# A change to a kernel

A Trainium2 kernel in Tile. Each change is traced through the code before it is run; then its result is given, and at the end why.

## The inputs

From the reference program:

~~~python
D_MODEL = 2048
BATCH = 1
SEQ = 256
DEPTH = 2
CHUNK = 64
Q_BLOCK = 128
N_MIXERS = 2
CONV_WIDTH = 31
N_HEADS = 16
QK_NOPE_DIM = 128
QK_ROPE_DIM = 64
V_HEAD_DIM = 128
Q_LORA_RANK = 512
KV_LORA_RANK = 512
D_FF = 4 * D_MODEL
ROPE_THETA = 10000.0
NORM_EPS = 1e-6
LN_EPS = 1e-5
N_CONV_LAYERS = (DEPTH + 1) // 2
N_MLA_LAYERS = DEPTH // 2
kernel_name = "hybrid_conformer_conv_mla_sqrelu_trunk"
_drawn_inputs = setup_inputs
def setup_inputs(seed: int = 0) -> dict:
    key = jax.random.key(seed)
    ks = iter(jax.random.split(key, 32))
    f32 = jnp.float32
    def dense(shape, fan_in):
        return jax.random.normal(next(ks), shape, f32) * (fan_in ** -0.5)
    def gain(shape):
        return 1.0 + 0.02 * jax.random.normal(next(ks), shape, f32)
    def bias(shape):
        return 0.02 * jax.random.normal(next(ks), shape, f32)
    Nc, Nm, D = N_CONV_LAYERS, N_MLA_LAYERS, D_MODEL
    x = jax.random.normal(next(ks), (BATCH, SEQ, D), f32)
    positions = jnp.broadcast_to(jnp.arange(SEQ, dtype=jnp.int32)[None, :], (BATCH, SEQ))
    return {
        "x": x,
        "positions": positions,
        "norm_mixer_g": gain((DEPTH, D)),
        "norm_mlp_g": gain((DEPTH, D)),
        "conv_w_pw1": dense((Nc, D, 2 * D), D),
        "conv_b_pw1": bias((Nc, 2 * D)),
        "conv_w_dw": dense((Nc, CONV_WIDTH, D), CONV_WIDTH),
        "conv_b_dw": bias((Nc, D)),
        "conv_ln_g": gain((Nc, D)),
        "conv_ln_b": bias((Nc, D)),
        "conv_w_pw2": dense((Nc, D, D), D),
        "conv_b_pw2": bias((Nc, D)),
        "mla_w_in": dense((Nm, D, Q_LORA_RANK + KV_LORA_RANK + QK_ROPE_DIM), D),
        "mla_q_norm_g": gain((Nm, Q_LORA_RANK)),
        "mla_kv_norm_g": gain((Nm, KV_LORA_RANK)),
        "mla_w_q_up": dense((Nm, Q_LORA_RANK, N_HEADS * (QK_NOPE_DIM + QK_ROPE_DIM)), Q_LORA_RANK),
        "mla_w_kv_up": dense((Nm, KV_LORA_RANK, N_HEADS * (QK_NOPE_DIM + V_HEAD_DIM)), KV_LORA_RANK),
        "mla_w_o": dense((Nm, N_HEADS * V_HEAD_DIM, D), N_HEADS * V_HEAD_DIM),
        "mlp_w1": dense((DEPTH, D, D_FF), D),
        "mlp_w2": dense((DEPTH, D_FF, D), D_FF),
        "final_norm_g": gain((D,)),
    }
def setup_inputs(seed=0):
    import zlib
    import numpy as np
    out = dict(_drawn_inputs(seed))
    spreads = {}
    factors = {'norm_mixer_g': 4.019,
     'conv_b_pw1': 4.105,
     'conv_ln_g': 3.94,
     'conv_ln_b': 4.626,
     'conv_b_pw2': 2.671,
     'mla_q_norm_g': 8.0,
     'mla_kv_norm_g': 8.0,
     'final_norm_g': 2.905}
    for name, (base, spread) in spreads.items():
        noise = np.random.default_rng([zlib.crc32(name.encode()), seed]).standard_normal(out[name].shape)
        drawn = base * np.exp(spread * noise) if base else spread * noise
        out[name] = __import__('jax').numpy.asarray(drawn.astype(out[name].dtype))
    for name, factor in factors.items():
        out[name] = (out[name] * factor).astype(out[name].dtype)
    return out
~~~

## The kernel

This version passes the check below. Parts that the changes do not touch are left out, as marked.

~~~python
import math
from contextlib import ExitStack
from fractions import Fraction
import concourse.bass as bass
import concourse.tile as tile
from concourse import mybir
from concourse._compat import with_exitstack
from concourse.masks import make_identity
F32 = mybir.dt.float32
F32R = mybir.dt.float32r
BF16 = mybir.dt.bfloat16
I32 = mybir.dt.int32
# ... lines 13 to 15 left out
P = 128
D = 2048
KC = D // P
T = 2
S = T * P
FF = 4 * D
NB = 512
NNB = D // NB
W = 31
PAD = W - 1
H = 16
DN = 128
DR = 64
DV = 128
QR = 512
KR = 512
CHUNK = 64
HALVES = 2
PAD_CONST = 24
PAD_SMALL = 16
PAD_RIGHT = 48
PAD_KV = 8
# ... lines 38 to 48 stand in the diff
N_WARM_GAP = 12
N_WARM_LN = (6, 13, 7, 13)
EPS = 1e-6
LN_EPS = 1e-5
SCALE = (DN + DR) ** -0.5
NEG = -1.0e30
TWO_PI = 2.0 * math.pi
def two_pi_parts(n, bits=6):
    rest = Fraction("6.283185307179586476925286766559005768394338798750")
    parts, lsb = [], Fraction(1, 8)
    for _ in range(n):
        q = (rest // lsb) * lsb
        parts.append(float(q))
        rest -= q
        lsb /= 1 << bits
    return parts
PI_PARTS = two_pi_parts(9)
@with_exitstack
# ... lines 67 to 92 left out
):
    nc = tc.nc
    PSUM = bass.MemoryType.PSUM
    const = ctx.enter_context(tc.tile_pool(name="const", bufs=1))
    main = ctx.enter_context(tc.tile_pool(name="main", bufs=1))
    wpool = ctx.enter_context(tc.tile_pool(name="wpool", bufs=2))
    small = ctx.enter_context(tc.tile_pool(name="small", bufs=2))
    psum, psum_cx = {}, [ExitStack()]
    def repool(name, **banks):
        psum_cx[0].close()
        psum_cx[0] = ExitStack()
        for kind, n in banks.items():
            psum[kind] = psum_cx[0].enter_context(tc.tile_pool(name=kind + name, bufs=n, space=PSUM, reuse_waits="tile"))
# ... lines 106 to 108 left out
    for i, eps in enumerate((EPS, LN_EPS)):
        eps_cols[eps] = pad_const[:, i : i + 1]
        nc.vector.memset(eps_cols[eps], eps)
    small.tile([P, PAD_SMALL], F32, tag="pad_small", name="pad_small", bufs=1)
    edge = ctx.enter_context(tc.tile_pool(name="edge", bufs=1, side="right"))
# ... lines 114 to 116 left out
    def nm(s):
        uid[0] += 1
        return f"{s}_{uid[0]}"
    def acc_tile():
        return psum["acc"].tile([P, NB], F32, tag="acc", name=nm("acc"))
    def tr_tile():
        return psum["tr"].tile([P, NB], F32, tag="tr", name=nm("tr"))
    def load(srcs, nj, parts=1):
        raw = wpool.tile([P, nj, sum(src.shape[-1] for src in srcs)], F32, tag="raw", name=nm("raw"), bufs=3)
        for h in range(parts):
            js = slice(h * nj // parts, (h + 1) * nj // parts)
            at = 0
            for src in srcs:
                nc.sync.dma_start(raw[:, js, at : at + src.shape[-1]], src[:, js, :])
                at += src.shape[-1]
        return raw
    def upper_half(raw, h):
        _, nj, cols = raw.shape
        js = slice(h * nj // 2, (h + 1) * nj // 2)
        hi = wpool.tile([P, nj // 2, cols], F32R, tag="hi", name=nm("hi"), bufs=WB)
        lo = wpool.tile([P, nj // 2, cols], F32R, tag="lo", name=nm("lo"), bufs=WB)
# ... lines 138 to 144 left out
    def split(raw, eng):
        half = raw.shape[1] // 2
        parts = [split_half(raw, h, eng) for h in range(2)]
        def at_j(j):
            hi, lo = parts[j // half]
            return hi[:, j % half, :], lo[:, j % half, :]
# ... lines 151 to 153 left out
    def rows(w, k0, nk, c0, n):
        return w[k0 * P : (k0 + nk) * P, c0 : c0 + n].rearrange(
            "(j p) n -> p j n", p=P
        )
    def mm3(ps, sh, sl, mh, ml, start, stop):
        nc.tensor.matmul(ps, sh, mh, start=start, stop=False)
        nc.tensor.matmul(ps, sl, mh, start=False, stop=False)
        nc.tensor.matmul(ps, sh, ml, start=False, stop=stop)
    def hi_part(ps, hi, scale=1.0):
        nc.scalar.activation(hi, ps, AF.Copy, scale=scale)
    def lo_part(ps, hi, lo, scale=None):
        if scale is None:
            nc.vector.tensor_tensor(lo, ps, hi.bitcast(F32), op=ALU.subtract)
        else:
            nc.vector.scalar_tensor_tensor(
                out=lo, in0=ps, scalar=scale, in1=hi.bitcast(F32), op0=ALU.mult, op1=ALU.subtract
            )
    def rsqrt(ms, n, eps, name, meanwhile=None):
# ... lines 172 to 174 left out
        nc.scalar.activation(t, ms, AF.Sqrt, bias=eps_cols[eps])
        nc.vector.tensor_scalar(v, ms, scalar1=eps, scalar2=None, op0=ALU.add)
        if meanwhile is not None:
# ... lines 178 to 186 left out
    def keep_warm(src, n):
        pt = acc_tile()
        for i in range(n):
            nc.tensor.transpose(pt[:, i % 4 * P : (i % 4 + 1) * P], src, ident)
# ... lines 191 to 198 left out
    def to_T(src, k0, hi, lo, gain):
        pt = tr_tile()
        for j in range(2):
            for t in range(T):
                nc.tensor.transpose(
                    pt[:, j * S + t * P : j * S + (t + 1) * P],
                    src[:, t, (k0 + j) * P : (k0 + j + 1) * P],
                    ident,
                )
        ps = [pt[:, j * S : (j + 1) * S] for j in range(2)]
        for j in range(2):
            hi_part(ps[j], hi(k0 + j), gain[:, k0 + j : k0 + j + 1])
        for j in range(2):
            lo_part(ps[j], hi(k0 + j), lo(k0 + j), gain[:, k0 + j : k0 + j + 1])
    repool("c", acc=4, tr=1, sum=3)
# ... lines 214 to 221 left out
    def stage_rows(pool, srcs, queue):
        stage = pool.tile([P, P], F32, tag="stage", name=nm("stage"), bufs=6)
        at = 0
        for v, r in srcs:
            queue.dma_start(stage[at : at + r, :], v.rearrange("a (c p) -> (a c) p", p=P))
            at += r
        return stage
    def turn(n, stage, pt):
        nc.tensor.transpose(pt[:, :n], stage[:n, :], ident[:n, :n])
    n_vecs, n_vecs2 = (sum(r for _, r in v) for v in (vec_rows, vec_rows2))
    vecs = const.tile([P, n_vecs + n_vecs2], F32, name="vecs")
    at, cols = 0, []
    for _, r in vec_rows + vec_rows2:
        cols.append(vecs[:, at : at + r])
        at += r
    g_mix, g_mlp, b_pw1, b_dw, ln_g, ln_b, g_q, g_kv = cols
# ... lines 238 to 240 left out
    def turn_block(n, gain, raw):
        def turn_squares(a, b):
            src = xs[32 * a : 32 * a + 32, :, n * NB : (n + 1) * NB].rearrange("p t (k b i) -> p b t k i", b=4, i=32)
# ... lines 244 to 249 left out
        return [lambda a=a, b=b: turn_squares(a, b) for a in range(4) for b in range(4)] + [
            lambda j=j: parts(j) for j in range(NB // P)
        ]
    steps = []
    def step(n=1000):
        while steps and n > 0:
            n -= 1
            steps.pop(0)()
    def right_pool(name, bufs):
        xt_cx[0].close()
        xt_cx[0] = ExitStack()
        return xt_cx[0].enter_context(tc.tile_pool(name=name, bufs=bufs, side="right", reuse_waits="tile"))
    ctx.callback(lambda: xt_cx[0].close())
    def open_xt(name):
        pool = right_pool(name, 1)
        xt[:] = [
            pool.tile([P, KC // NNB, 2 * S], F32R, name=nm("xt")) for _ in range(NNB)
# ... lines 267 to 271 left out
    scratch = main.tile([P, NB], F32, name="scratch")
    xh_kt = lambda k, t: xh(k)[:, t * P : (t + 1) * P]
    xl_kt = lambda k, t: xl(k)[:, t * P : (t + 1) * P]
    def residual_stage(last, gain, r_scale=None, raw=None, by_steps=()):
        ssq = small.tile([P, T, NNB + 1], F32, tag="ssq", name=nm("ssq")) if last else None
        def columns(n, half):
            return slice(n * NB + (half or 0) * NB // 2, (n + 1) * NB - (half == 0) * NB // 2)
        def add(n, ps, t, half=None):
            sl = columns(n, half)
            if r_scale is None:
                nc.vector.tensor_tensor(xs[:, t, sl], ps[t], xs[:, t, sl], op=ALU.add)
            else:
                nc.vector.scalar_tensor_tensor(
                    out=xs[:, t, sl], in0=ps[t], scalar=r_scale[:, t : t + 1], in1=xs[:, t, sl],
                    op0=ALU.mult, op1=ALU.add,
                )
        def prepare(n, only=None, half=None):
            sl = columns(n, half)
            if last:
# ... lines 291 to 293 left out
                elif gain is not None:
                    for j in range(2):
                        to_T(xs, 4 * n + 2 * j, xh, xl, gain)
                for t in range(T) if only is None else [only]:
                    i = n + (half or 0)
# ... lines 299 to 302 left out
    def product_A(w, k_lo, nk, hi, lo, add, prepare, blocks=range(NNB), due=(), finish=None, before=None):
        due = list(due)
        for n in blocks:
            ps = [acc_tile() for _ in range(T)]
            n_end = 3 if finish is not None and n == blocks[-1] else 0
            wjs = []
            def products(u, t, to_end=True):
                for j in range(4):
                    k = 4 * u + j
                    mm3(ps[t], hi(k, t), lo(k, t), *wjs[u](j), k == 0, k == nk - 1 - 4 * (not to_end))
            for u in range(nk // 4):
                wjs.append(load_split([rows(w, k_lo + 4 * u, 4, n * NB, NB)], 4))
                if u < nk // 4 - n_end:
                    for j in range(4):
                        k = 4 * u + j
                        for t in range(T):
                            mm3(ps[t], hi(k, t), lo(k, t), *wjs[u](j), k == 0, k == nk - 1)
                while due:
# ... lines 321 to 324 left out
            if n_end:
                for t in range(T):
                    halves = t == T - 1
                    for u in range(nk // 4 - n_end, nk // 4 - halves):
                        products(u, t, not halves)
                    add(n, ps, t)
                    if not halves:
                        prepare(n, t)
                    else:
                        h = NB // 2
                        for c in range(2):
                            o = acc_tile()[:, :h]
# ... lines 337 to 343 left out
            else:
                for t in range(T):
                    add(n, ps, t)
                due.append(n)
        while due:
            prepare(due.pop(0))
    def mlp(layer, ssq, next_gain, finish=None, before=None, beside=None):
        with ExitStack() as cx:
            mp = cx.enter_context(tc.tile_pool(name=f"mp{layer}", bufs=1, reuse_waits="tile"))
# ... lines 353 to 355 left out
            turned = None if next_gain is None else mp.tile([P, NB // P, S], F32, name=nm("turned"))
            for hf in range(HALVES):
                hh, hl = [], []
                for g in range(nkh // 4):
                    ps = [acc_tile() for _ in range(4)]
                    c0 = (hf * nkh + 4 * g) * P
                    for u in range(KC // 4):
                        if u == KC // 4 - 1:
                            step()
                        wj = load_split([rows(mlp_w1[layer], 4 * u, 4, c0, NB)], 4)
                        for j in range(4):
                            k = 4 * u + j
                            wh, wl = wj(j)
                            for b in range(4):
                                bs = slice(b * P, (b + 1) * P)
                                nc.tensor.matmul(ps[b], wh[:, bs], xhl(k), start=k == 0, stop=False)
                                nc.tensor.matmul(ps[b][:, :S], wl[:, bs], xh(k), start=False, stop=k == KC - 1)
                        step(6)
                    if beside is not None and g == 2:
                        beside(mp)
                        beside = None
                    gh = mp.tile([P, 4, S], F32R, tag="gh", name=nm("gh"), bufs=nkh // 4)
                    gl = mp.tile([P, 4, S], F32R, tag="gl", name=nm("gl"), bufs=nkh // 4)
                    for b2 in range(2):
                        v = mp.tile([P, 2, S], F32, tag="v", name=nm("v"), bufs=2)
                        for b in range(2):
                            o = ps[2 * b2 + b]
# ... lines 383 to 388 left out
                    hh.append(gh)
                    hl.append(gl)
# ... lines 391 to 393 left out
                nssq, add, prepare = residual_stage(
                    hf == HALVES - 1, next_gain, r2, turned, () if turned is None else range(NNB - 1)
                )
                product_A(
# ... lines 398 to 404 left out
                    finish=(lambda t: finish(nssq, t)) if finish is not None and hf == HALVES - 1 else None,
# ... lines 406 to 408 left out
    with ExitStack() as cx:
        cv = cx.enter_context(tc.tile_pool(name="cv", bufs=1, reuse_waits="tile"))
        cv2 = cx.enter_context(tc.tile_pool(name="cv2", bufs=2, reuse_waits="tile"))
        NW = W * KC // 4
        w_dw = const.tile([P, W * KC], F32, name="w_dw")
        X_PARTS = [(0, D // 2, 3 * D // 4, D), (0, D // 2, 7 * D // 8, D)]
        X_PARTS = [list(zip(c, c[1:])) for c in X_PARTS]
# ... lines 416 to 430 left out
        def conv_load(n):
# ... lines 432 to 437 left out
            elif n < NU + KC // 2:
                raws[n] = load([rows(conv_w_pw2[0], 2 * (n - NU), 2, 0, 2 * NB)], 2)
        def conv_half(n, h):
            if n < NU + KC // 2:
                wjs[n, h] = split_half(raws[n], h, nc.gpsimd if n <= NU else nc.vector)
        def conv_split(n):
            conv_half(n, 0)
            conv_half(n, 1)
        def conv_w(n, j):
            half = raws[n].shape[1] // 2
            hi, lo = wjs[n, j // half]
            return hi[:, j % half, :], lo[:, j % half, :]
        def conv_mm(c, k0, nk=4, terms=((0, 0), (0, 1), (1, 0))):
            for k in range(k0, k0 + nk):
                w = conv_w(UC * c + k // 8, k % 8)
                for b in range(2):
                    bs = slice(b * P, (b + 1) * P)
                    for i, j in terms:
                        nc.tensor.matmul(
                            pss[c][b][:, :S], w[i][:, bs], (xh, xl)[j](k), start=k == i + j == 0,
                            stop=k == KC - 1 and i == 1,
                        )
# ... lines 460 to 466 stand in the diff
            sg = cv2.tile([P, S], F32, tag="sg", name=nm("sg"), bufs=1)
            va, ga = pss.pop(c)
            nc.scalar.activation(sg, ga[:, :S], AF.Sigmoid, bias=b_pw1[:, KC + c : KC + c + 1])
            if c in (0, KC - 1):
                nc.vector.scalar_tensor_tensor(
                    out=ub[:, PAD:], in0=va[:, :S], scalar=b_pw1[:, c : c + 1], in1=sg, op0=ALU.add, op1=ALU.mult
                )
            else:
                vb = cv2.tile([P, S], F32, tag="vb", name=nm("vb"), bufs=1)
                nc.scalar.activation(vb, va[:, :S], AF.Identity, bias=b_pw1[:, c : c + 1])
                nc.gpsimd.tensor_tensor(ub[:, PAD:], vb, sg, op=ALU.mult)
        def product(c, w, bias=None):
            pr = cv2.tile([P, S], F32, tag="tp", name=nm("tp"), bufs=W - LAST_PE - LAST_DVE + 5)
            if bias is None:
                nc.scalar.activation(pr, ubs[c][:, w : w + S], AF.Copy, scale=tap(c, w))
            else:
                nc.scalar.activation(pr, ubs[c][:, w : w + S], AF.Identity, bias=bias, scale=tap(c, w))
            return pr
        def diag(c, w):
            dg = cv2.tile([P, P], F32, tag="dg", name=nm("dg"), bufs=LAST_PE)
            nc.scalar.activation(dg, ident, AF.Copy, scale=tap(c, w))
            return dg
        dgs, last_sum = [], []
        def last_products(w0, w1):
            for w in range(w0, w1):
                nc.tensor.matmul(
# ... lines 493 to 519 stand in the diff
            )
        def dve_step(c, i):
            if i == 2:
                del left[c]
# ... lines 524 to 563 stand in the diff
            for f in fill:
                f()
        def to_tokens(c):
            if c % 2 == 0:
                cts[c // 2] = acc_tile() if c == KC - 2 else tr_tile()
            ct = cts[c // 2]
            for t in range(T):
                q = 2 * t + c % 2
                nc.tensor.transpose(
                    ct[:, q * P : (q + 1) * P], ca[:, c, t * P : (t + 1) * P], ident
                )
        def ln_stats(c):
            p, ct = c // 2, cts[c // 2]
            steps = []
            for t in range(T):
                cs = ct[:, t * S : (t + 1) * S]
                if p < KC // 2 - 2:
                    mean, m2 = stats[:, t, p, 1:2], stats[:, t, p, 2:3]
                    nc.scalar.activation(scratch[:, :S], cs, AF.Copy, scale=1.0 / S, accum_out=mean)
                    nc.scalar.activation(scratch[:, :S], cs, AF.Square, bias=mean, scale=-1.0, accum_out=m2)
                else:
                    at = 2 * p - KC // 2 + 2
                    out = stats[:, t, at : at + 2, :].rearrange("p a b -> p (a b)")
                    steps.append(lambda out=out, cs=cs: nc.vector.bn_stats(out, cs))
            return steps
        for n in range(3):
            conv_load(n)
        w_rows = []
        for i in range(4):
            w_rows.append(cv.tile([P, P], F32, tag="stage", name=nm("stage"), bufs=6))
            taps = conv_w_dw[0].rearrange("w (c p) -> (w c) p", p=P)[i * NW : (i + 1) * NW, :]
            nc.sync.dma_start(w_rows[i][:NW, :], taps)
        with tc.manual_schedule():
            warm(AF.Sqrt)
            misc = acc_tile()
            turn(n_vecs, vecs_rows, misc)
            nc.vector.tensor_copy(vecs[:, :n_vecs], misc[:, :n_vecs])
            xst = cv.tile([P, NNB, 6], F32, name="xst")
            xsq = cv.tile([P, 3], F32, name="xsq")
            xmv = cv.tile([P, 2], F32, name="xmv")
            ms0 = cv.tile([P, T], F32, name="ms0")
            for i, (c0, c1) in enumerate(X_PARTS[1]):
                nc.scalar.activation(xn[:, 1, c0:c1], xs[:, 1, c0:c1], AF.Square, accum_out=xsq[:, i : i + 1])
            for n in range(NNB):
                nc.vector.bn_stats(xst[:, n, :], xs[:, 0, n * NB : (n + 1) * NB])
# ... lines 609 to 625 stand in the diff
            for t in range(T):
                turn0(range(8, 12), t)
            busy(N_WARM[2])
            nc.vector.tensor_tensor(xsq[:, 0:1], xsq[:, 0:1], xsq[:, 1:2], op=ALU.add)
            nc.vector.bn_aggr(xmv, xst.rearrange("p a b -> p (a b)"))
            nc.vector.scalar_tensor_tensor(
                out=ms0[:, 0:1], in0=xmv[:, 0:1], scalar=xmv[:, 0:1], in1=xmv[:, 1:2], op0=ALU.mult, op1=ALU.add
            )
            nc.vector.tensor_scalar(
                ms0[:, 1:2], xsq[:, 2:3], scalar1=xsq[:, 0:1], scalar2=1.0 / D, op0=ALU.add, op1=ALU.mult
            )
            r0 = rsqrt(ms0, T, EPS, "n")
            for t in range(T):
                nc.tensor.transpose(
                    misc[:, t * P : (t + 1) * P], r0[:, t : t + 1].broadcast_to([P, P]), ident
                )
            r_row = xn[:, 0, 0:S]
            nc.vector.tensor_copy(r_row, misc[:, :S])
            conv_half(0, 0)
            pss[0] = [acc_tile() for _ in range(2)]
            for i in range(N_WARM[3]):
                nc.tensor.transpose(pss[0][1][:, :P], ident, ident)
            def scaled(*ks):
                for k in ks:
                    nc.vector.scalar_tensor_tensor(
                        out=where[k], in0=where[k], scalar=g_mix[0][:, k : k + 1], in1=r_row,
                        op0=ALU.mult, op1=ALU.mult,
                    )
# ... lines 654 to 669 stand in the diff
            upper(g[0])
            lower(g[0])
            upper(g[1])
            scaled(2)
            lower(g[1])
            scaled(3)
            conv_mm(0, 0, 2, upper_x)
# ... lines 677 to 702 stand in the diff
            for c in range(1, KC + 1):
                n = UC * c
                conv_load(n + 3)
                if c == 4:
# ... lines 707 to 717 stand in the diff
                    uppers = [upper_half(raws[NU + 1], h) for h in range(2)]
                    c = KC - 1
                    nc.vector.tensor_tensor(half(c), pcs[c][0], sides[c][0], op=ALU.add)
                    nc.vector.tensor_tensor(ca[:, c, :], last_sum[0], halves[c], op=ALU.add)
                    conv_load(n + 4)
                    break
                pss[c] = [acc_tile() for _ in range(2)]
                if c > 1:
                    conv_half(n + 1, 0)
# ... lines 727 to 748 stand in the diff
            to_tokens(KC - 2)
            to_tokens(KC - 1)
            for f in ln_stats(KC - 1):
                f()
            keep_warm(ident, N_WARM_LN[1])
            mv = small.tile([P, T, 2], F32, tag="mv", name=nm("mv"))
            for t in range(T):
                nc.vector.bn_aggr(mv[:, t, :], stats[:, t, :, :].rearrange("p a b -> p (a b)"))
            repool("m", acc=6, tr=2)
            mean, scale = (tr_tile()[:, :S] for _ in range(2))
            def spread(dst, src):
                for t in range(T):
                    nc.tensor.transpose(dst[:, t * P : (t + 1) * P], src(t).broadcast_to([P, P]), ident)
            spread(mean, lambda t: mv[:, t, 0:1])
            def ln_op(k, n, row, op):
                o = ca[:, k : k + n, :]
                row = row.rearrange("p (a n) -> p a n", a=1).broadcast_to([P, n, S])
                nc.vector.tensor_tensor(o, o, row, op=op)
# ... lines 767 to 769 left out
            spread(scale, lambda t: rl[:, t : t + 1])
            ps2 = [[acc_tile() for _ in range(T)] for _ in range(2)]
            def ln_norm(k, n=2):
                ln_op(k, n, mean, ALU.subtract)
                ln_op(k, n, scale, ALU.mult)
            def ln_swish(k, n=2):
                for j in range(k, k + n):
                    nc.scalar.activation(
                        ca[:, j, :], ca[:, j, :], AF.Silu, bias=ln_b[:, j : j + 1], scale=ln_g[:, j : j + 1]
# ... lines 779 to 786 left out
            ln_op(0, 1, scale, ALU.mult)
# ... lines 788 to 796 left out
            for m in range(NP):
# ... lines 798 to 801 left out
                for j in range(2):
# ... lines 803 to 805 left out
                    late = {0: 1, 2: 2}.get(k)
                    groups = [terms] if late is None else [terms[:late] + terms[late + 1 :], [terms[late]]]
                    for g, group in enumerate(groups):
                        for b in range(2):
                            bs = slice(b * NB, (b + 1) * NB)
                            for t in range(T):
                                for i, (x_kt, w) in enumerate(group):
# ... lines 813 to 816 left out
                conv_split(NU + m + 2)
                conv_load(NU + m + 5)
                for q in {NP - 3: (0, 1, 4), NP - 2: (5, 2, 3), NP - 1: (6, 7)}.get(m, ()):
                    t, i = divmod(q, NNB)
                    sl = slice(i * NB, (i + 1) * NB)
                    nc.vector.tensor_tensor(xs[:, t, sl], xs[:, t, sl], b2[:, sl], op=ALU.add)
        ssq, add, prepare = residual_stage(True, g_mlp[0], raw=ca[:, : NB // P, :], by_steps=(2, 3))
# ... lines 824 to 830 left out
    def rotary_tables(pool):
        place = pool.tile([P, 2, S], F32, tag="v", name=nm("v"), bufs=2).rearrange("p a n -> p (a n)")
        at = [0]
        def room(n):
            at[0] += n
            return place[:, at[0] - n : at[0]]
# ... lines 837 to 850 left out
        def turns(dst, src, unit):
# ... lines 852 to 859 left out
        turns(k1, an, BIG)
# ... lines 861 to 865 left out
        turns(k2, an2, 1.0)
# ... lines 867 to 884 left out
    with ExitStack() as cx:
        at = cx.enter_context(tc.tile_pool(name="at", bufs=1, reuse_waits="tile"))
        at2 = cx.enter_context(tc.tile_pool(name="at2", bufs=2, reuse_waits="tile"))
        def rope(dst, src, t, nh, eng):
# ... lines 889 to 891 left out
            m = [at2.tile([P, 4, HR], F32, tag=f"m{i}", name=nm("m"), bufs=1)[:, :nh, :] for i in range(4)]
# ... lines 893 to 905 left out
        def unit(key, srcs, shape):
            pieces[key] = len(units)
            units.append((srcs, shape))
# ... lines 909 to 930 left out
        for m in range(H // 2):
            unit(("o", m), [rows(mla_w_o[0], 2 * m, 2, 0, 2 * NB)], [P, 2, 2 * NB])
        raws, parts = {}, {}
        def u_load(n):
            if n < len(units):
                srcs, shape = units[n]
                raw = raws[n] = wpool.tile(shape, F32, tag="raw", name=nm("raw"), bufs=3)
                for i, src in enumerate(srcs):
# ... lines 939 to 945 left out
        def w_at(key, j):
            n = pieces[key]
            half = units[n][1][1] // 2
            hi, lo = parts[n, j // half]
            return hi[:, j % half, :], lo[:, j % half, :]
        def start_unit(key, h):
            n = pieces[key]
            pending.append((n + LOOK, h))
        pending = []
        def prefetch(n=9):
            while pending and n > 0:
# ... lines 957 to 961 left out
        pad_kv = at.tile([P, PAD_KV], F32, name="pad_kv")
        nc.gpsimd.memset(pad_kv, 0.0)
        kvh = at.tile([P, KR // P, S], F32R, name="kvh")
        kvl = at.tile([P, KR // P, S], F32R, name="kvl")
        qh = at.tile([P, QR // P, S], F32R, name="qh")
        ql = at.tile([P, QR // P, S], F32R, name="ql")
        kpA = at.tile([P, S], F32R, name="kpA")
        kpB = at.tile([P, S], F32R, name="kpB")
        qpB = [at.tile([P, HG, S], F32R, name=f"qpB{i}") for i in range(2)]
# ... lines 971 to 981 left out
        pad_o = at.tile([P, PAD_O], F32, name="pad_o")
        nc.gpsimd.memset(pad_o, 0.0)
        oh = at.tile([P, H, S], F32R, name="oh")
        ol = at.tile([P, H, S], F32R, name="ol")
# ... lines 986 to 1004 left out
        def kv_piece(g, i, c):
# ... lines 1006 to 1011 left out
            po = acc_tile()
# ... lines 1013 to 1029 left out
        def qn_piece(g, i):
# ... lines 1031 to 1035 left out
            o = acc_tile()[:, :S]
# ... lines 1037 to 1043 left out
        def qp_piece(g, t):
            key = ("qp", g)
            start_unit(key, t)
            o = acc_tile()[:, : HG * DR]
# ... lines 1048 to 1056 left out
            later.append([4 if g == 0 else 3, lambda: qp_parts(qp, hl)])
        later = []
        def piece(work):
            due = list(later)
# ... lines 1061 to 1069 left out
        def qp_turn(g, m):
            pt = tr_tile()
            for i in range(2):
                for t in range(T):
                    nc.tensor.transpose(
                        pt[:, i * S + t * P : i * S + (t + 1) * P],
# ... lines 1076 to 1081 left out
            o = pt.rearrange("p (i n) -> p i n", i=2)
# ... lines 1083 to 1093 left out
        sides = [(0, 0, P), (1, P, S)]
        scs, prs, zss, pTs = {}, {}, {}, {}
        def scores(h):
            g, i = divmod(h, HG)
            ss = scs[h] = acc_tile()
# ... lines 1099 to 1101 left out
            for t, at_, n in sides:
# ... lines 1103 to 1108 left out
            for t, at_, n in sides:
                nc.vector.tensor_reduce(mx[:, t : t + 1], ss[:, at_ : at_ + n], axis=AX.X, op=ALU.max)
            nc.vector.tensor_scalar(mx, mx, scalar1=-SCALE, scalar2=None, op0=ALU.mult)
            for t, at_, n in sides:
                nc.scalar.activation(
                    pr[:, at_ : at_ + n], ss[:, at_ : at_ + n], AF.Exp, bias=mx[:, t : t + 1], scale=SCALE,
                    accum_out=zs[:, t : t + 1],
                )
        def weights(h):
            pr, zs = prs[h], zss.pop(h)
            nc.vector.reciprocal(zs, zs)
            for t, at_, n in sides:
                q = pr[:, at_ : at_ + n]
                nc.vector.tensor_scalar(q, q, scalar1=zs[:, t : t + 1], scalar2=None, op0=ALU.mult)
        def weights_turn(h):
            pr = prs.pop(h)
            pt = tr_tile()
            for b in range(3):
                nc.tensor.transpose(pt[:, b * P : (b + 1) * P], pr[:, b * P : (b + 1) * P], ident)
            pT = pTs[h] = gp[0].tile([P, 3 * P], F32, tag="pT", name=nm("pT"))
            nc.scalar.activation(pT, pt[:, : 3 * P], AF.Copy)
        def values(h):
            g, i = divmod(h, HG)
            pT = pTs.pop(h)
            vs = slice(i * DV, (i + 1) * DV)
            o = acc_tile()[:, :S]
            nc.tensor.matmul(o, vvs[g][:, 0, vs], pT[:, :S], start=True, stop=False)
            nc.tensor.matmul(o[:, P:], vvs[g][:, 1, vs], pT[:, S:], start=False, stop=True)
            hi_part(o, oh[:, h, :])
            lo_part(o, oh[:, h, :], ol[:, h, :])
# ... lines 1139 to 1141 left out
        def o_piece(k):
            m, j = divmod(k, 2)
            if k == 0:
                ps_o.extend([[acc_tile() for _ in range(T)] for _ in range(2)])
            start_unit(("o", m), j)
            wh, wl = w_at(("o", m), j)
            for b in range(2):
                bs = slice(b * NB, (b + 1) * NB)
                for t in range(T):
                    mm3(ps_o[b][t], oh_kt(k, t), ol_kt(k, t), wh[:, bs], wl[:, bs], k == 0, k == H - 1)
        with tc.manual_schedule():
# ... lines 1153 to 1158 left out
            ckv = at.tile([P, T, KR + DR], F32, tag="cx", name="ckv")
            ps = [[acc_tile() for _ in range(2)] for _ in range(T)]
            for k in range(KC):
# ... lines 1162 to 1167 left out
                for t in range(T):
                    for i in range(2):
                        ns = slice(i * NKV, (i + 1) * NKV)
                        mm3(ps[t][i][:, :NKV], xh_kt(k, t), xl_kt(k, t), wh[:, ns], wl[:, ns], k == 0, k == KC - 1)
            for t in range(T):
                for i in range(2):
                    nc.scalar.activation(
                        ckv[:, t, i * NKV : (i + 1) * NKV], ps[t][i][:, :NKV], AF.Copy, scale=r[:, t : t + 1]
                    )
            ps = [acc_tile() for _ in range(T)]
            for k in range(KC):
# ... lines 1179 to 1183 left out
                for t in range(T):
                    mm3(ps[t], xh_kt(k, t), xl_kt(k, t), wh, wl, k == 0, k == KC - 1)
                if k == 0:
                    sq = squares(ckv, KR)
                if k == 3:
                    normed(ckv, KR, sq)
                    kps = []
                    for t in range(T):
                        kp = at2.tile([P, 1, DR], F32, tag="kp", name=nm("kp"), bufs=1)
# ... lines 1193 to 1197 left out
                        kps.append(hhl.rearrange("p a b -> p (a b)").bitcast(F32))
# ... lines 1199 to 1202 left out
                if k == 13:
                    pt = tr_tile()
                    for t in range(T):
                        nc.tensor.transpose(pt[:, t * P : (t + 1) * P], kps[t][:, : 2 * DR], ident)
                        nc.tensor.transpose(pt[:DR, S + t * P : S + (t + 1) * P], kps[t][:, 2 * DR :], ident)
                    nc.scalar.activation(kpA, pt[:, :S], AF.Copy)
                    nc.scalar.activation(kpB[:DR, :], pt[:DR, S:], AF.Copy)
            cq = at.tile([P, T, QR], F32, tag="cx", name="cq")
            for t in range(T):
                nc.scalar.activation(cq[:, t, :], ps[t], AF.Copy, scale=r[:, t : t + 1])
            sq = squares(cq, QR)
            gp.append(right_pool("gp", 2))
# ... lines 1215 to 1238 left out
            for g in range(NG):
                for i in range(HG):
# ... lines 1241 to 1251 left out
                    if h > 1:
                        values(h - 2)
# ... lines 1254 to 1260 left out
                elif g + 2 == NG:
                    work = [lambda k=k: o_piece(k) for k in range(H - HG)]
            weights_turn(H - 1)
            values(H - 2)
            for k in (H - 4, H - 3):
                o_piece(k)
            values(H - 1)
# ... lines 1268 to 1271 left out
        ssq, add, prepare = residual_stage(
            True, g_mlp[1], raw=cq.rearrange("p t n -> p (t n)").rearrange("p (k s) -> p k s", s=S), by_steps=(2, 3)
        )
# ... lines 1275 to 1278 left out
    with tc.tile_pool(name="fin", bufs=1, reuse_waits="tile") as fp:
        gf = fp.tile([P, D], F32, name="gf")
        nc.scalar.dma_start(gf, final_norm_g.rearrange("(a n) -> a n", a=1).partition_broadcast(P))
        def gained(t, n):
            sl = slice(n * NB, (n + 1) * NB)
            nc.vector.tensor_tensor(xs[:, t, sl], xs[:, t, sl], gf[:, sl], op=ALU.mult)
        def finish(ssq, t):
# ... lines 1286 to 1295 left out
            nc.scalar.activation(w, ssq[:, t, n : n + 1], AF.Sqrt, scale=1.0 / D, bias=part[t])
# ... lines 1297 to 1302 left out
            cuts = [0, NB // 2, NB, 2 * NB, 3 * NB, D]
            for i, (c0, c1) in enumerate(zip(cuts, cuts[1:])):
# ... lines 1305 to 1309 left out
                elif i in (1, 3):
                    nc.scalar.activation(ob, ob, AF.Copy, scale=y)
# ... lines 1312 to 1314 left out
                if i in (1, 3) and t == T - 1:
                    stores.append((dst, ob))
# ... lines 1317 to 1321 left out
        def before(ssq):
            for t in range(T):
# ... lines 1324 to 1326 left out
                part.append(m)
# ... lines 1328 to 1335 left out
def kernel(**inputs):
# ... lines 1337 to 1343 left out
    for name, a in given.items():
        arrays[f"in_{name}"] = a
        args.append(nc.dram_tensor(f"in_{name}", a.shape, mybir.dt.from_np(a.dtype), kind="ExternalInput").ap())
    args.append(nc.dram_tensor("out_0", (1, S, D), F32, kind="ExternalOutput").ap())
# ... lines 1348 to 1351 left out
~~~

## The check

Each version is built for the chip and then run in the instruction-level simulator with its race detector on. The run must end, and the outputs must be finite and agree with the reference within bounds. A version can fail by a data race, a semaphore race, a deadlock, NaN or inf, wrong values, a read of memory that it has not written, or a refusal by the build. The simulator fills memory that was never written with NaN and refuses most reads of bytes that still belong to an earlier tile. Tile gives a tile its slot at its first write; tiles of one tag take their slots in the order in which the code first writes them, while other ready work may be reordered; a deadlock over slots is found when the kernel is built. The race detector takes semaphore waits and drains, with what follows from them, as order. Queue order serves between TensorE's matmuls and transposes, except in the row-tile case below; on another engine it does not order a compute instruction's write after an earlier compute instruction's read, whatever the distance. It also counts as data races, when nothing orders them, two engines on one PSUM bank and 32-partition quadrant, reads included; two matmuls from different row tiles of one tiling mode into one bank and quadrant; and two Pool instructions in which different Q7 cores both read or both write the same 16 partitions, the cores being counted from each operand's start partition. A wait on an engine's compute instruction covers its earlier compute instructions. Most reads of SBUF or PSUM bytes last written under another tensor's name are refused, padding included.

## Change 1, to the kernel above

~~~diff
--- before.py
+++ after.py
@@ -38,11 +38,9 @@
 PAD_O = 56
 WB = 6
 LOOK = WB // 2 - 1
-SIDE = {0: 1, 1: 1, KC - 3: 3, KC - 2: 6}
-OPEN = {0: 1, KC - 2: 8}
-LEAD = {0: 1, 1: 2, KC - 2: 2, KC - 1: W}
+SIDE = {KC - 3: 2, KC - 2: 6}
 SECOND_END = {KC - 2: 8}
-SIDE_ALL, OPEN_ALL, LEAD_ALL = 2, 6, 11
+SIDE_ALL, SECOND_END_ALL, JOIN_AT = 1, 5, 9
 LAST_PE, LAST_DVE = 15, 6
 FILL_AT = 14
 N_WARM = (5, 0, 16, 12)
@@ -460,7 +458,9 @@
         pss, ubs, pcs, cts, sides, left = {}, {}, {}, {}, {}, {}
         tap = lambda c, w: w_dw[:, w * KC + c : w * KC + c + 1]
         def sum_tile():
-            return psum["sum"].tile([P, NB], F32, tag="sum", name=nm("sum"))
+            return psum["sum"].tile([P, NB], F32, tag="sum", name=nm("sum"), bufs=2)
+        def sum2_tile():
+            return psum["sum"].tile([P, NB], F32, tag="sum2", name=nm("sum2"), bufs=1)
         def glu(c):
             ub = ubs[c] = cv2.tile([P, PAD + S], F32, tag="ub", name=nm("ub"), bufs=3)
             (nc.vector if c in (0, KC - 1) else nc.gpsimd).memset(ub[:, 0:PAD], 0.0)
@@ -493,27 +493,31 @@
                     last_sum[0], dgs[w], ubs[KC - 1][:, w : w + S], start=w == 0, stop=w == LAST_PE - 1
                 )
         def start_sum(c, w0=0):
-            pcs[c] = [sum_tile()[:, :S] for _ in range(2 if c < KC - 1 else 1)]
-            nc.scalar.activation(
-                pcs[c][0], ubs[c][:, w0 : w0 + S], AF.Identity, bias=b_dw[:, c : c + 1], scale=tap(c, w0)
-            )
+            pcs[c] = [sum_tile()[:, :S]] + [sum2_tile()[:, :S]] * (c < KC - 1)
+            for i, ps in enumerate(pcs[c]):
+                nc.scalar.activation(
+                    ps, ubs[c][:, w0 + i : w0 + i + S], AF.Identity, bias=0.0 if i else b_dw[:, c : c + 1],
+                    scale=tap(c, w0 + i),
+                )
         def start_sides(c, n):
-            sides[c] = [product(c, w) for w in range(1, 1 + n)]
-            left[c] = list(range(1 + n, W))
+            sides[c] = [product(c, w) for w in range(2, 2 + n)]
+            left[c] = list(range(2 + n, W))
         def start_last():
             c = KC - 1
-            last_sum.append(acc_tile()[:, :S])
+            last_sum.append(sum2_tile()[:, :S])
             keep_warm(ident, N_WARM_GAP)
             last_products(0, LAST_PE // 2)
             start_sum(c, LAST_PE)
             sides[c] = [product(c, w) for w in range(LAST_PE + 1 + LAST_DVE, W)]
         def side_sum(c):
-            ps = sides[c][c == KC - 2 :]
+            ps = sides[c]
             step = 1
             while step < len(ps):
                 for i in range(0, len(ps) - step, 2 * step):
                     nc.gpsimd.tensor_tensor(ps[i], ps[i], ps[i + step], op=ALU.add)
                 step *= 2
+        def side_join(c):
+            nc.gpsimd.tensor_tensor(halves[c], halves[c], sides[c][0], op=ALU.add)
         def add_tap(out, c, w, base):
             nc.vector.scalar_tensor_tensor(
                 out=out, in0=ubs[c][:, w : w + S], scalar=tap(c, w), in1=base, op0=ALU.mult, op1=ALU.add
@@ -524,40 +528,38 @@
                 nc.vector.tensor_tensor(ca[:, c, :], pcs[c][0], halves.pop(c), op=ALU.add)
                 return
             w = left[c].pop(0)
-            ends = i == 1 and len(left[c]) < SECOND_END.get(c, 2)
-            add_tap(half(c) if ends else pcs[c][i], c, w, pcs[c][i] if i == 0 or c in second else sides[c][0])
-            if i == 1:
-                second.add(c)
-            if ends and c == KC - 2:
-                nc.gpsimd.tensor_tensor(halves[c], halves[c], sides[c][1], op=ALU.add)
+            ends = i == 1 and len(left[c]) == second_end(c)
+            add_tap(half(c) if ends else pcs[c][i], c, w, pcs[c][i])
             if c == KC - 1 and not left[c]:
                 del left[c]
-        second, turns, halves = set(), {}, {}
+        turns, halves = {}, {}
+        second_end = lambda c: SECOND_END.get(c, SECOND_END_ALL)
         def half(c):
             halves[c] = cv2.tile([P, S], F32, tag="half", name=nm("half"), bufs=2)
             return halves[c]
-        def dve_taps(n_open, newest=None, fill=()):
+        def dve_taps(newest, fill=()):
             n, fill = 0, list(fill)
-            lead = LEAD.get(newest, LEAD_ALL)
-            while sum(len(v) + 1 for v in left.values()) > n_open:
+            while any(c < newest or c == KC - 1 or len(v) > second_end(c) for c, v in left.items()):
                 ready = []
                 for c in sorted(left):
-                    m, end = len(left[c]), SECOND_END.get(c, 2)
+                    m = len(left[c])
                     if c == KC - 1:
                         ready += [(c, 0)]
-                    elif m > end:
-                        ready += [(c, 0)] + [(c, 1)] * (c != newest or n >= lead)
-                    else:
-                        ready += [(c, 1 if m == end else 0 if m else 2)]
+                    elif c < newest:
+                        ready += [(c, 0)] if m else [(c, 2)] * (n >= JOIN_AT)
+                    elif m > second_end(c) + 1:
+                        ready += [(c, 0), (c, 1)]
+                    elif m > second_end(c):
+                        ready += [(c, 1)]
                 last = turns.get("last")
-                if last is not None and newest is not None and last[0] < newest and 1 < n < lead:
+                if last is not None and last[0] < newest:
                     ready.sort(key=lambda r: r[0] != newest)
                 free = [r for r in ready if r != last and not (r[1] == 2 and last is not None and last[0] == r[0])]
                 if fill and (not free or n >= FILL_AT):
                     fill.pop(0)()
                     turns["last"] = None
                     continue
-                pick = (free or ready)[0]
+                pick = (free or ready or [(min(left), 2)])[0]
                 dve_step(*pick)
                 turns["last"] = pick
                 n += 1
@@ -609,17 +611,19 @@
             def busy(n):
                 for _ in range(n):
                     nc.tensor.transpose(misc[:, 3 * P :], ident, ident)
-            groups = [[0], [1]] + [[k, k + 1] for k in range(2, KC, 2)]
-            where, banks = {}, {}
-            def bank(k0, pt):
-                for i in range(2):
-                    banks[k0 + i] = pt
-                    where[k0 + i] = pt[:, i * S : (i + 1) * S]
+            groups = [[0], [1]] + [[k, k + 1] for k in range(2, 10, 2)] + [[10], [11], [12, 13], [14, 15]]
+            where, tiles = {}, {}
+            def bank(pt, *ks):
+                tiles[ks[0]] = pt
+                for i, k in enumerate(ks):
+                    where[k] = pt[:, i * S : (i + 1) * S]
             def turn0(ks, t):
                 for k in ks:
                     nc.tensor.transpose(where[k][:, t * P : (t + 1) * P], xs[:, t, k * P : (k + 1) * P], ident)
-            for i in range(6):
-                bank(2 * i, tr_tile() if i == 0 else sum_tile() if i < 4 else acc_tile())
+            for k in range(2):
+                bank(acc_tile() if k else tr_tile(), k, k + 10)
+            for k in range(2, 10, 2):
+                bank(sum_tile() if k < 6 else sum2_tile() if k == 6 else acc_tile(), k, k + 1)
             for t in range(T):
                 turn0(range(8), t)
                 busy(N_WARM[t])
@@ -654,16 +658,17 @@
             def part(ks, p):
                 return xt[ks[0] // 4][:, ks[0] % 4 : ks[0] % 4 + len(ks), p * S : (p + 1) * S]
             def turned(ks):
-                at = ks[0] % 2 * S
-                return banks[ks[0]][:, at : at + len(ks) * S].rearrange("p (a n) -> p a n", n=S)
+                if len(ks) == 1:
+                    return where[ks[0]].rearrange("p (a n) -> p a n", a=1)
+                return tiles[ks[0]].rearrange("p (a n) -> p a n", n=S)
             def upper(ks):
                 nc.scalar.activation(part(ks, 0), turned(ks), AF.Copy)
             def lower(ks):
                 nc.vector.tensor_tensor(part(ks, 1), turned(ks), part(ks, 0).bitcast(F32), op=ALU.subtract)
             g = groups
             first, upper_x, lower_x, last = ((0, 0), (0, 1)), ((0, 0),), ((0, 1),), ((1, 0),)
-            def late_turn(k0, pt):
-                bank(k0, pt)
+            def late_turn(k0):
+                bank(sum_tile(), k0, k0 + 1)
                 for t in range(T):
                     turn0((k0, k0 + 1), t)
             scaled(0, 1)
@@ -677,26 +682,25 @@
             conv_half(0, 1)
             conv_load(3)
             vecs2_rows = stage_rows(cv, vec_rows2, nc.sync)
-            conv_mm(0, 0, 1, lower_x)
-            conv_mm(0, 1, 1, lower_x)
-            late_turn(12, tr_tile())
+            conv_mm(0, 0, 2, lower_x)
             conv_mm(0, 0, 2, last)
-            for i in range(2, 9):
+            for i in range(2, len(g)):
                 upper(g[i])
-                if i < 8:
+                if i < len(g) - 1:
                     scaled(*g[i + 1])
                 lower(g[i])
-                if i in (2, 4, 5, 6, 7, 8):
-                    conv_half(*{2: (1, 0), 4: (1, 1), 5: (2, 0), 6: (2, 1), 7: (3, 0), 8: (3, 1)}[i])
-                if i == 2:
-                    late_turn(14, sum_tile())
-                if i == 8:
-                    vt, wt = sum_tile(), tr_tile()
+                if i in (2, 4, 5, 7):
+                    conv_half(*{2: (1, 0), 4: (1, 1), 5: (2, 0), 7: (2, 1)}[i])
+                if i in (2, 3):
+                    late_turn(8 + 2 * i)
+                if i == len(g) - 1:
+                    conv_split(3)
+                    vt, wt = sum2_tile(), tr_tile()
                     turn(n_vecs2, vecs2_rows, vt)
                     for j in range(4):
                         nc.tensor.transpose(wt[:, j * NW : (j + 1) * NW], w_rows[j][:NW, :], ident[:NW, :NW])
-                conv_mm(0, 2 * i - 2, 2, first)
-                conv_mm(0, 2 * i - 2, 2, last)
+                conv_mm(0, g[i][0], len(g[i]), first)
+                conv_mm(0, g[i][0], len(g[i]), last)
             nc.vector.tensor_copy(vecs[:, n_vecs:], vt[:, :n_vecs2])
             nc.vector.tensor_copy(w_dw, wt[:, : 4 * NW])
             conv_load(4)
@@ -707,11 +711,12 @@
                     nc.sync.dma_start(b2, conv_b_pw2[0:1, :].partition_broadcast(P))
                 glu(c - 1)
                 if c == KC:
+                    side_join(KC - 2)
                     start_last()
                     to_tokens(KC - 3)
                     last_products(LAST_PE // 2, LAST_PE)
                     left[KC - 1] = list(range(LAST_PE + 1, LAST_PE + 1 + LAST_DVE))
-                    dve_taps(0, KC - 1, ln_stats(KC - 3))
+                    dve_taps(KC - 1, ln_stats(KC - 3))
                     side_sum(KC - 1)
                     for h in range(2):
                         wjs[NU, h] = lower_half(*uppers[h], nc.gpsimd)
@@ -727,22 +732,23 @@
                 start_sum(c - 1)
                 start_sides(c - 1, SIDE.get(c - 1, SIDE_ALL))
                 if c > 1:
+                    side_join(c - 2)
                     conv_half(n + 1, 1)
-                if c > 3 and c % 2:
-                    ln_stats(c - 4)
                 if c == KC - 1:
                     uppers = [upper_half(raws[NU], h) for h in range(2)]
                 side_sum(c - 1)
-                dve_taps(OPEN.get(c - 1, OPEN_ALL), c - 1)
+                dve_taps(c - 1)
                 conv_load(n + 4)
                 conv_mm(c, 0, 8)
                 if c < KC - 1:
                     conv_split(n + 2)
+                if c > 2:
+                    to_tokens(c - 3)
+                    if c % 2 == 0:
+                        ln_stats(c - 3)
                 conv_mm(c, 8)
                 if c > KC - 4:
                     dgs.extend(diag(KC - 1, w) for w in range(len(dgs), min(len(dgs) + 8, LAST_PE)))
-                if c > 2:
-                    to_tokens(c - 3)
                 conv_mm(c, 12)
             warm(AF.Sqrt)
             keep_warm(ident, N_WARM_LN[0])
~~~

### Trace

1. Hunks in order.
 - Constants: OPEN, LEAD, SIDE_ALL=2 go; SIDE={13:2,14:6}, SIDE_ALL=1, SECOND_END_ALL=5, JOIN_AT=9.
 - `sum_tile` gets bufs=2; new tag `sum2`, bufs=1, same PSUM pool.
 - `start_sum` starts both chains from ACT (taps 0 and 1); sides start at tap 2; `last_sum` moves from acc to sum2; `side_join` is new on GpSimd.
 - `dve_step` and `dve_taps`: new end rule and ordering.
 - Opening turns: k and k+10 share a bank for k=0,1; groups [10],[11] are single; late turns go to sum.
 - First-channel loop: `conv_half`, `late_turn`, vt and wt are re-placed.
 - Main loop: `side_join` calls added, `to_tokens` and `ln_stats` moved.

2. PSUM total. `repool("c", acc=4, tr=1, sum=3)` makes 8 banks. Tags sum (2) and sum2 (1) fill the 3, so there is no growth.

3. Opening turns. Tiles are: misc acc; k=0 tr with {0,10}; k=1 acc with {1,11}; k=2 and k=4 sum; k=6 sum2; k=8 acc. Accs so far are misc, {1,11} and {8,9}. The two `pss[0]` tiles make five over four slots. The warm transposes write `pss[0][1]` first (fourth slot), then `pss[0][0]` takes misc's slot, whose last read, `tensor_copy(r_row, misc[:, :S])`, is earlier in code. The count was also five before. No cycle.

4. Are all 16 k written before they are read? `turn0(range(8), t)` and `turn0(range(8, 12), t)` cover 0..11. `late_turn(8 + 2 * i)` gives 12 at i=2 and 14 at i=3. `scaled(12,13)` comes at i=7, `scaled(14,15)` at i=8. Late turn 12 takes the sum slot of {2,3}, last read by `lower(g[2])` just above; 14 takes the slot of {4,5}, last read by `lower(g[3])` just above. Covered.

5. Shapes. A single group gives `where[k]`, [P,256], rearranged to [P,1,256], and `part` is [P,1,S]. A pair gives the whole 512-column tile as [P,2,256]. `tiles` has keys 0,1,2,4,6,8,12,14, and the pairs use 2,4,6,8,12,14. For [10], `part` takes `xt[2]` row 2; for [11], row 3. They match.

6. Does bank sharing disturb values? These transposes do not accumulate, and k=10 lies in columns S..2S of k=0's bank. All turns into these banks precede `scaled(0, 1)`. The ACT read of 10 and the DVE work on that bank are the same tile, which Tile orders by bank.

7. Weights in channel 0. `conv_w` needs halves (0,0) for k 0..3, (0,1) for 4..7, (1,0) for 8..11 and (1,1) for 12..15. They are split before the loop, before the loop, at i=2 and at i=4. First uses of unit 1 are i=5 (k=8) and i=8 (k=12). Eight halves use WB=6 slots: (3,0) and (3,1) at i=9 reuse unit 0's, whose last matmuls are at i=4. `conv_load(4)` reuses raw 1, split by i=4. `conv_load(5)` reuses raw 2, split by i=7.

8. Accumulation flags. `start=k == i + j == 0` fires in `conv_mm(0, 0, 2, upper_x)` at k=0, the first matmul in each bank after the warm ones. The merged `lower_x` call never starts, as i+j=1. Stop falls at k=15, i=1 in the last group. Lengths 2,2,2,2,1,1,2,2 after the first two k cover all 16.

9. vt and wt. `sum2_tile()` reuses {6,7}, read at i=4; `tr_tile()` reuses {0,10}, where 10 is read at i=6. Both are written at i=9 and copied out on VectorE before `start_sum(0)`.

10. Taps. For a usual channel, `start_sum` gives tap 0 with the bias and tap 1 with `bias=0.0`; side tap 2; left 3..30 (28). Channel 13: sides 2,3; left 4..30. Channel 14: sides 2..7; left 8..30 (23). Channel 15: PE 0..14, `start_sum` w0=15, left 16..21, sides 22..30. Each tap occurs once. PSUM gets fp32 writes from ScalarE, which is legal.

11. `dve_taps(0)`: m=28. While m>6 chains 0 and 1 alternate; at m=6 only (0,1) is ready, and after the pop `len(left[c]) == 5`, so the half is written. Can chain 0 skip that crossing? No: `elif m > second_end(c)` offers only (c,1) at m=6. Channel 14 ends likewise at 8.

12. `dve_taps(1)`: left {0:5, 1:28}. Channel 0 runs chain 0 five times, then the join once n≥9. If the newest is done and the older one waits under JOIN_AT, ready is empty and `(min(left), 2)` is the join. The loop ends. `side_join(0)` is emitted before this call and after the half of `dve_taps(0)`, so the half exists and carries the side sum before `halves.pop`. For channel 14, `side_join(KC - 2)` precedes `start_last`.

13. `dve_taps(15)`: left {14:8, 15:6}. Channel 15 offers (15,0) until deleted; `i == 1` never occurs for it. Fourteen steps are done before channel 14's join, so n≥9 holds; the two bn_stats fills pop where no free step exists, or at the end. It finishes.

14. Slots in the loop. sum: channels c-2 and c-1 are live; `start_sum(c-1)` takes c-3's slot, joined one call earlier. sum2: pcs[c-2][1] was last read by the ending step one call earlier. half: c-3's is joined before c-1's is written. tp: 6 + 9 = 15 against bufs 31-15-6+5 = 15. ub: c-4's last tap is in `dve_taps(c-3)`, so three suffice.

15. Channel 15's sum2. `last_sum` is taken, then `start_sum` evaluates `[sum2_tile()[:, :S]] * False`: a second sum2 tile is created and dropped. Would it claim the single slot while `last_sum` accumulates? A slot is given at the first write, and this tile has none. `pad_small` is also created and, in the printed lines, never written. `last_sum` keeps its bank across both `last_products` calls, with start only at w=0.

16. Moved reads. `to_tokens(c-3)` at trip c reads `ca[:, c-3]`, joined in `dve_taps(c-2)` on trip c-1. At c=16, 13 was joined at c=15. `ln_stats(c-3)` runs at c=4,6..14 for 1,3..11, after the odd half of its tr bank; the next tr tile is written at the next odd trip. p≤5 issues at once, so the dropped return value is empty.

17. Side sums. Six products: 0+1, 2+3, 4+5, then 0+2, then 0+4; all are included, and `ps = sides[c]` no longer skips the first. GpSimd touches SBUF only. The VectorE joins have one PSUM input and one SBUF input.

18. Weighing. No step found a fault. The riskiest new item is the sum2 bank at the end of the convolution with its unused second tile; slot-at-first-write closes it. The riskiest new access is GpSimd's in-place `side_join` on the half between two VectorE steps, closed by its place after the half's writer and before the join, with Tile's own waits. The forecast is that the check is passed.

Verdict before the run: it passes the check (chance of passing: 85 in 100).

### Result

The version passed the check.

## Why change 1 passed

A near version read memory that it had not written, or went out of bounds:

~~~text
RuntimeError: Attempt to read data for sbuf tensor ca_117 (id: 20) accessed memory that's potentially conflicting with
  - xn_115 (line 419, id: 18)
~~~

From that version to this one:

~~~diff
--- before.py
+++ after.py
@@ -540,5 +540,5 @@
         def dve_taps(newest, fill=()):
             n, fill = 0, list(fill)
-            while len(left) > 1 or newest in left and (newest == KC - 1 or len(left[newest]) > second_end(newest)):
+            while any(c < newest or c == KC - 1 or len(v) > second_end(c) for c, v in left.items()):
                 ready = []
                 for c in sorted(left):
@@ -547,5 +547,5 @@
                         ready += [(c, 0)]
                     elif c < newest:
-                        ready += [(c, 0)] if m else [(c, 2)] * (n >= JOIN_AT or len(left) == 1)
+                        ready += [(c, 0)] if m else [(c, 2)] * (n >= JOIN_AT)
                     elif m > second_end(c) + 1:
                         ready += [(c, 0), (c, 1)]
@@ -560,5 +560,5 @@
                     turns["last"] = None
                     continue
-                pick = (free or ready)[0]
+                pick = (free or ready or [(min(left), 2)])[0]
                 dve_step(*pick)
                 turns["last"] = pick
~~~

The tightest place is the last call, `dve_taps(KC - 1, ln_stats(KC - 3))`. It starts with eight taps of channel 14 and six of channel 15. The previous step was on channel 14, so the sort puts 15 first and the two alternate. Channel 15 takes its sixth tap at step 11, when channel 14 has had five. `del left[c]` then removes the newest channel while three taps and the join of 14 are open. The condition `any(c < newest or c == KC - 1 or len(v) > second_end(c) for c, v in left.items())` still holds through `c < newest`. The three taps follow with the two `bn_stats` fills between them, and the join writes `ca[:, c, :]` at step 15.

The near version looped on `len(left) > 1 or newest in left and (...)`. With only 14 in `left`, both parts are false, so the call stops without the join. `to_tokens(KC - 2)` then reads a part of `ca` that nobody wrote. The message names `ca_117` and bytes of `xn_115`, which fits. Which read of that part is meant is open, as the message prints no channel. The deciding rule is the simulator's refusal of bytes still held by another tile. The other differing lines do not act: every call takes at least 14 steps before `ready` could run out, above `JOIN_AT`.

On a chip. No chip run of this version is shown, and a pass in the simulator leaves that open.

The trace in hindsight. The forecast was right. Step 13 decided it: fourteen tap steps (8 and 6) precede channel 14's join, and the loop goes on to it. It did not work out that channel 15 empties first, at step 11, which is the case the loop condition must survive. Step 12's fallback to `(min(left), 2)` was put as a conditional and is never reached. The pass settles the doubts of steps 14 and 15 under the checker: the slot turns of sum, sum2 and half, and the unwritten second sum2 tile.

To carry over. When a build-time work loop over several channels gets a new end condition, run the last call by hand with the newest channel emptying first, and check that the older channel's final write is still emitted before its reader.
